# A change to a kernel

A Trainium2 kernel in Tile. Each change is traced through the code before it is run; then its result is given, and at the end why.

## The inputs

From the reference program:

~~~python
D_MODEL = 1024
BATCH = 1
SEQ = 512
DEPTH = 1
N_HEADS = 16
N_KV_HEADS = 2
GROUP = N_HEADS // N_KV_HEADS
HEAD_DIM = 64
WINDOW = 128
BLOCK = 128
ATTN_SCALE = 1.0 / math.sqrt(HEAD_DIM)
NEG_INF = -1e30
POOL_WINDOWS = (2, 4, 8, 16)
N_POOL_GROUPS = len(POOL_WINDOWS)
POOL_GROUP = 128
POOL_W = N_POOL_GROUPS * POOL_GROUP
Q_W = N_HEADS * HEAD_DIM
KV_W = N_KV_HEADS * HEAD_DIM
IN_W = Q_W + 2 * KV_W + POOL_W + 2 * D_MODEL
SPLITS = (Q_W, Q_W + KV_W, Q_W + 2 * KV_W, Q_W + 2 * KV_W + POOL_W, Q_W + 2 * KV_W + POOL_W + D_MODEL)
PEER_HEADS = 8
N_KEYS = 128
N_EXPERTS = N_KEYS * N_KEYS
D_KEY = 256
D_HALF = D_KEY // 2
PEER_TOPK = 16
PEER_CHUNK = 128
EPS = 1e-5
MIX_WIDTH = D_MODEL
ATTN_WIDTH = MIX_WIDTH // 2
ATTN_HEADS = ATTN_WIDTH // HEAD_DIM
SGU_WIDTH = MIX_WIDTH - ATTN_WIDTH
SGU_GROUP_DIM = 64
SGU_GROUPS = SGU_WIDTH // SGU_GROUP_DIM
SGU_CHUNK = 128
DILATED_PATTERNS = ((128, 1), (512, 4), (2048, 16))
BLOCK_Q = 128
ROPE_THETA = 500000.0
def setup_inputs(seed=0):
    out = dict(first_inputs(seed))
    for name, value in second_inputs(seed + 1).items():
        if name != "x":
            out[name + "_2"] = value
    return out
def setup_inputs(seed=0):
    import zlib
    import numpy as np
    out = dict(_drawn_inputs(seed))
    spreads = {}
    factors = {'attn_sinks': 5.386, 'sgu_ln_gain_2': 6.123, 'sgu_ln_bias_2': 33.727}
    for name, (base, spread) in spreads.items():
        noise = np.random.default_rng([zlib.crc32(name.encode()), seed]).standard_normal(out[name].shape)
        drawn = base * np.exp(spread * noise) if base else spread * noise
        out[name] = __import__('jax').numpy.asarray(drawn.astype(out[name].dtype))
    for name, factor in factors.items():
        out[name] = (out[name] * factor).astype(out[name].dtype)
    return out
~~~

## The kernel

This version passes the check below. Parts that the changes do not touch are left out, as marked.

~~~python
from contextlib import ExitStack
import numpy as np
import concourse.bass as bass
import concourse.tile as tile
from concourse import mybir
from concourse._compat import with_exitstack
F32 = mybir.dt.float32
F32R = mybir.dt.float32r
BF16 = mybir.dt.bfloat16
I32 = mybir.dt.int32
U32 = mybir.dt.uint32
AF = mybir.ActivationFunctionType
OP = mybir.AluOpType
AX = mybir.AxisListType
PSUM = bass.MemoryType.PSUM
S = 512
D = 1024
NT = S // 128
ND = D // 128
NEG = -1e30
NPARK = 68
NLEAD = 3
GATH = (0, 1, 2, 2)
PARKS = ((), (2, 2), (2, 2), (2, 2))
OGV = ((), (0, 2), (0, 2), (0, 2))
INV_FREQ = [1.0, 0.1939227432012558, 0.03760603070259094, 0.007292664609849453,
            0.0014142135623842478, 0.00027424818836152554, 5.3182957344688475e-05, 1.0313385246263351e-05]
TWO_PI = [6.28125, 0.0019378662109375, -2.562999725341797e-06, 3.968374517882012e-09]
PI_LO = 3.1415925
def row_bcast(ap, n):
    return bass.AP(tensor=ap.tensor, offset=ap.offset, ap=[[0, 128], [1, n]])
@with_exitstack
def body(ctx: ExitStack, tc: tile.TileContext, A: dict, out: bass.AP):
    nc = tc.nc
    V, SC, PE, GP, SY = nc.vector, nc.scalar, nc.tensor, nc.gpsimd, nc.sync
    const = ctx.enter_context(tc.tile_pool(name="const", bufs=1, reuse_waits="tile"))
    sm = ctx.enter_context(tc.tile_pool(name="sm", bufs=8, reuse_waits="tile"))
    ident = const.tile([128, 128], F32, name="ident")
    b_in = const.tile([128, 30], F32, name="b_in")
    pool_scale = const.tile([128, 4], F32, name="pool_scale")
    eps = const.tile([128, 2], F32, name="eps")
    V.memset(eps[:, 0:1], 1e-5)
    V.memset(eps[:, 1:2], 1e-6)
    def sqrt_ahead(after):
        w = sm.tile([128, 1], F32, name="warm", bufs=1)
        SC.activation(w, after, AF.Square)
        SC.activation(w, w, AF.Sqrt)
    sqrt_ahead(eps[:, 0:1])
    gn = ctx.enter_context(tc.tile_pool(name="gn", bufs=2, reuse_waits="tile"))
    def gain(name):
        g = gn.tile([128, D], F32, name="gain", tag="gain")
        SY.dma_start(g, row_bcast(A[name], D))
        return g
    def f(ap):
        return ap.bitcast(F32)
    def rstd_newton(var, which):
        w = sm.tile([128, 4], F32, name="nw")
        x, y, a, r = [w[:, k:k + 1] for k in range(4)]
        V.tensor_scalar(x, var, (1e-5, 1e-6)[which], None, op0=OP.add)
        V.tensor_scalar(a.bitcast(U32), x.bitcast(U32), 1, None, op0=OP.logical_shift_right)
        V.tensor_scalar(y.bitcast(U32), a.bitcast(U32), -1.0, 1597463007.0, op0=OP.mult, op1=OP.add)
        for c in (-3.0, -12.0, -768.0):
            V.scalar_tensor_tensor(a, x, y, y, op0=OP.mult, op1=OP.mult)
            V.scalar_tensor_tensor(y, a, c, y, op0=OP.add, op1=OP.mult)
        V.tensor_scalar(r, y, -1.0 / 8192.0, None, op0=OP.mult)
        return r
    def rstd_of(ss, n, which):
        sd = sm.tile([128, 1], F32, name="sd")
        SC.activation(sd, ss, AF.Sqrt, bias=eps[:, which:which + 1], scale=1.0 / n)
        r = sm.tile([128, 1], F32, name="rs")
        V.reciprocal(r, sd)
        return r
    def sumsq(junk_pool, x, n, scale=1.0):
        junk = junk_pool.tile([128, n], BF16, name="junk", tag="junk", bufs=1)
        ss = sm.tile([128, 1], F32, name="ss")
        SC.activation(junk, x, AF.Square, scale=scale, accum_out=ss)
        return ss
    def split_psum(ps, hi, lo, scale=None):
        if scale is None:
            SC.activation(hi, ps, AF.Copy)
            V.tensor_tensor(lo, ps, f(hi), op=OP.subtract)
        else:
            SC.activation(hi, ps, AF.Copy, scale=scale)
            V.scalar_tensor_tensor(lo, ps, scale, f(hi), op0=OP.mult, op1=OP.subtract)
    wps = []
    def wload(src, shape):
        pool = wps[-1]
        raw = pool.tile(shape, F32, name="wraw", tag="wraw", bufs=3)
        SY.dma_start(raw, src)
        hi = pool.tile(shape, F32R, name="whi", tag="whi")
        SC.activation(hi, raw, AF.Copy)
        lo = pool.tile(shape, F32R, name="wlo", tag="wlo")
        V.tensor_tensor(lo, raw, f(hi), op=OP.subtract)
        return hi, lo
    def mm3(ps, ah, al, bh, bl, start, stop):
        PE.matmul(ps, lhsT=ah, rhs=bh, start=start, stop=False)
        PE.matmul(ps, lhsT=ah, rhs=bl, start=False, stop=False)
        PE.matmul(ps, lhsT=al, rhs=bh, start=False, stop=stop)
    def to_feature(pst, xs_of, hi, lo, tiles=range(NT), nd=ND):
        for t in tiles:
            xs = xs_of(t)
            sl = slice(t * 128, (t + 1) * 128)
            for c in range(nd // 4):
                ps = pst.tile([128, 4, 128], F32, name="tr", tag="tr")
                for k in range(4):
                    d = 4 * c + k
                    PE.transpose(ps[:, k, :], xs[:, d * 128:(d + 1) * 128], ident)
                split_psum(ps, hi[:, 4 * c:4 * c + 4, sl], lo[:, 4 * c:4 * c + 4, sl])
    def fm_block(ps, wh, wl, xh, xl, nk):
        for k in range(nk):
            mm3(ps, wh[:, k, :], wl[:, k, :], xh[:, k, :], xl[:, k, :], k == 0, k == nk - 1)
    def halves(mm_pool, srcs, xh, xl, fill, parts=(0, 1)):
        ws = [wload(src, [128, ND, 128]) for src in srcs]
        pss = [mm_pool.tile([128, S], F32, name="mm", tag="mm") for _ in srcs]
        for part in parts:
            sl = slice(part * 256, part * 256 + 256)
            if part == parts[1]:
                fill()
            for (wh, wl), ps in zip(ws, pss):
                fm_block(ps[:, sl], wh, wl, xh[:, :, sl], xl[:, :, sl], ND)
        return pss
    def whole(x):
        return lambda k, sl: x[:, k, sl]
    def token_major(pools, wname, cols, nk, xh, xl, sink, lead=1, group=2, order=range(NT)):
        for n, c in enumerate(cols):
            pss = {t: p.tile([128, 512], F32, name="mm", tag="mm") for t, p in zip(order, pools)}
            kp0 = 0
            while kp0 < nk // 2:
                size = lead if n == 0 and kp0 == 0 else 1
                if kp0 + group >= nk // 2:
                    size = group
                kps = range(kp0, min(kp0 + size, nk // 2))
                ws = {kp: wload(A[wname][c, kp], [128, 2, 512]) for kp in kps}
                for t in order:
                    sl = slice(t * 128, (t + 1) * 128)
                    for kp in kps:
                        wh, wl = ws[kp]
                        for kk in range(2):
                            k = 2 * kp + kk
                            mm3(pss[t], xh(k, sl), xl(k, sl), wh[:, kk, :], wl[:, kk, :],
# ... lines 141 to 144 left out
    with ExitStack() as st:
        wps.append(st.enter_context(tc.tile_pool(name="wpa", bufs=3, reuse_waits="tile")))
        ft = st.enter_context(tc.tile_pool(name="ft", bufs=2, reuse_waits="tile"))
        zq = st.enter_context(tc.tile_pool(name="zq", bufs=1, reuse_waits="tile"))
        sgp = st.enter_context(tc.tile_pool(name="sgp", bufs=1, reuse_waits="tile"))
        pmm = st.enter_context(tc.tile_pool(name="pmm", bufs=3, space=PSUM, reuse_waits="tile"))
        pst = st.enter_context(tc.tile_pool(name="pst", bufs=2, space=PSUM, reuse_waits="tile"))
        xh = ft.tile([128, ND, S], F32R, name="xh", tag="fh")
        xl = ft.tile([128, ND, S], F32R, name="xl", tag="fl")
        poh = zq.tile([128, 4, S], F32R, name="poh")
        pol = zq.tile([128, 4, S], F32R, name="pol")
        first = {}
        with ExitStack() as s1:
            wk = s1.enter_context(tc.tile_pool(name="wkn", bufs=2, reuse_waits="tile"))
            xts = []
            for t in range(NT):
                xt = wk.tile([128, D], F32, name="xt", bufs=4)
# ... lines 162 to 166 left out
            def xs_of(t):
                xt = xts[t]
                r = rstd_of(sumsq(wk, xt, D), D, 0)
                xs = wk.tile([128, D], F32, name="xs")
                V.scalar_tensor_tensor(xs, xt, r, g_mix, op0=OP.mult, op1=OP.mult)
                return xs
# ... lines 173 to 177 left out
        def zblock(blk):
            if blk in first:
                return first.pop(blk)
            wh, wl = wload(A["w_in"][blk], [128, ND, 128])
            ps = pmm.tile([128, S], F32, name="mm", tag="mm")
            fm_block(ps, wh, wl, xh, xl, ND)
            return ps
        with ExitStack() as s1:
            psc = s1.enter_context(tc.tile_pool(name="psc", bufs=1, space=PSUM, reuse_waits="tile"))
            zp = s1.enter_context(tc.tile_pool(name="zp", bufs=1, reuse_waits="tile"))
            mask = zp.tile([128, 256], F32, name="mask")
            SY.dma_start(mask, A["mask_swa"])
            sink = zp.tile([128, 16], F32, name="sink")
            SY.dma_start(sink, row_bcast(A["attn_sinks"], 16))
            recip = zp.tile([128, 4, 16], F32, name="recip")
            SY.dma_start(recip, A["pool_recip"])
            qT = zp.tile([128, 8, S], F32, name="qT")
            kT = zp.tile([128, S], F32, name="kT")
            vT = zp.tile([128, S], F32, name="vT")
            vtok = zp.tile([128, NT, 128], F32, name="vtok")
# ... lines 198 to 204 left out
            tps = pst.tile([128, 4, 128], F32, name="tr", tag="tr")
# ... lines 206 to 208 left out
            with ExitStack() as s2:
                wk = s2.enter_context(tc.tile_pool(name="wkp", bufs=2, reuse_waits="tile"))
                wgr = wk.tile([128, 4, 128], F32, name="wgr", bufs=1)
                SY.dma_start(wgr, A["w_pool_grp"])
                wgh = wk.tile([128, 4, 128], F32R, name="wgh", bufs=1)
                wgl = wk.tile([128, 4, 128], F32R, name="wgl", bufs=1)
                split_psum(wgr, wgh, wgl)
                for j in range(4):
                    ps = zblock(10 + j)
                    p = wk.tile([128, 16 + S], F32, name="pz")
# ... lines 219 to 221 left out
                    for lv in range(j + 1):
                        nx = wk.tile([128, 16 + S], F32, name="pw")
# ... lines 224 to 226 left out
                    ad = wk.tile([128, S], F32, name="pad", bufs=1)
# ... lines 228 to 230 left out
                    ah = wk.tile([128, S], F32R, name="pah", bufs=1)
                    al = wk.tile([128, S], F32R, name="pal", bufs=1)
                    split_psum(ad, ah, al)
                    ps = psc.tile([128, S], F32, name="sc", tag="sc", bufs=2)
                    mm3(ps, wgh[:, j, :], wgl[:, j, :], ah, al, True, True)
                    split_psum(ps, poh[:, j, :], pol[:, j, :], pool_scale[:, j:j + 1])
            att = s1.enter_context(tc.tile_pool(name="att", bufs=2, reuse_waits="tile"))
            oh = ft.tile([128, ND, S], F32R, name="oh", tag="fh")
            ol = ft.tile([128, ND, S], F32R, name="ol", tag="fl")
            for i in range(NT):
                nk = 1 if i == 0 else 2
                k0 = (i + 1 - nk) * 128
                o = att.tile([128, D], F32, name="otok", bufs=1)
                for g in range(2):
                    sl = slice(64 * g, 64 * g + 64)
                    mx = sm.tile([128, 8], F32, name="mx")
                    sb = att.tile([128, 8, 256], F32, name="sb")
                    for h in range(8):
                        if h % 2 == 0:
                            sp2 = psc.tile([128, 2, 256], F32, name="sc", tag="sc", bufs=2)
# ... lines 251 to 257 left out
                    m = sm.tile([128, 8], F32, name="m")
                    V.tensor_tensor(m, mx, sk, op=OP.max)
                    es = sm.tile([128, 8], F32, name="es")
                    V.tensor_tensor(es, sk, m, op=OP.subtract)
                    SC.activation(es, es, AF.Exp)
                    nm = sm.tile([128, 8], F32, name="nm")
                    V.tensor_scalar(nm, m, -1.0, None, op0=OP.mult)
                    sums = sm.tile([128, 8], F32, name="sums")
# ... lines 266 to 270 left out
                    po = psc.tile([128, 8, 64], F32, name="pv", tag="pv")
                    for hp in range(4):
                        tp = pst.tile([128, 4, 128], F32, name="tr", tag="tr")
                        pt = att.tile([128, 4, 128], F32, name="pt")
# ... lines 275 to 291 left out
                for c in range(2):
                    tp = pst.tile([128, 4, 128], F32, name="tr", tag="tr")
# ... lines 294 to 298 left out
            for c in range(8):
                for w in range(2):
                    blk = 14 + 8 * w + c
                    ps = zblock(blk)
                    s_ = sgp.tile([128, S], F32, name=f"sg{w}{c}")
                    SC.activation(s_, ps, AF.Sigmoid, bias=b_in[:, blk:blk + 1])
                    gates.append(s_)
        resid = ctx.enter_context(tc.tile_pool(name="resid", bufs=1, side="right", reuse_waits="tile"))
        hres = resid.tile([128, NT, D], F32, name="hres")
        for t in range(NT):
            SY.dma_start(hres[:, t, :], A["x"][t * 128:(t + 1) * 128, :])
        with ExitStack() as s1:
            pmx = s1.enter_context(tc.tile_pool(name="pmx", bufs=2, space=PSUM, reuse_waits="tile"))
            mh = ft.tile([128, ND, S], F32R, name="mh", tag="fh")
            ml = ft.tile([128, ND, S], F32R, name="ml", tag="fl")
            for c in range(8):
                sg = gates[2 * c:2 * c + 2]
                wh, wl = wload(A["w_attn_up"][c], [128, ND, 128])
                ps = pmm.tile([128, S], F32, name="mm", tag="mm")
                fm_block(ps, wh, wl, oh, ol, ND)
                V.tensor_tensor(sg[0], sg[0], ps, op=OP.mult)
                wh, wl = wload(A["w_pool_up"][c], [128, 4, 128])
                ps = pmm.tile([128, S], F32, name="mm", tag="mm")
                fm_block(ps, wh, wl, poh, pol, 4)
                V.tensor_tensor(sg[1], sg[1], ps, op=OP.mult)
                V.tensor_tensor(sg[0], sg[0], sg[1], op=OP.add)
                split_psum(sg[0], mh[:, c, :], ml[:, c, :])
            def to_h(c, t, ps):
                sl = slice(c * 512, (c + 1) * 512)
                V.tensor_tensor(hres[:, t, sl], hres[:, t, sl], ps, op=OP.add)
            sqrt_ahead(sg[0][:, 0:1])
            token_major([pmm] * 3 + [pmx], "w_o", range(2), ND, whole(mh), whole(ml), to_h)
    with ExitStack() as st:
        wp = st.enter_context(tc.tile_pool(name="wpb", bufs=4, reuse_waits="tile"))
        wps.append(wp)
        keep = st.enter_context(tc.tile_pool(name="keep", bufs=1, reuse_waits="tile"))
        dram = st.enter_context(tc.tile_pool(name="dram", bufs=1, space=bass.MemoryType.DRAM))
        hp = st.enter_context(tc.tile_pool(name="hp", bufs=4, reuse_waits="tile"))
        gt = st.enter_context(tc.tile_pool(name="gt", bufs=4, reuse_waits="tile"))
        psh = st.enter_context(tc.tile_pool(name="psh", bufs=2, space=PSUM, reuse_waits="tile"))
        TD = S - 128
        TG = 16
        NG = TD // TG
        wdr = dram.tile([NG, 128, 128, TG], F32, name="wdr")
        park = dram.tile([max(NPARK, 1), 128, TD], F32, name="park")
        gff = gain("g_ffn")
        io = keep.tile([128, 128], F32, name="io")
        SY.dma_start(io, row_bcast(A["iota"], 128))
        xtok = keep.tile([128, D], F32, name="xtok")
        ix = keep.tile([128, 128], I32, name="ix")
        gw0 = keep.tile([128, 128], F32, name="gw0")
        xh = keep.tile([128, ND, S], F32R, name="x2h")
        xl = keep.tile([128, ND, S], F32R, name="x2l")
        mix = ExitStack()
        pmm = mix.enter_context(tc.tile_pool(name="pmm2", bufs=2, space=PSUM, reuse_waits="tile"))
        with ExitStack() as s1:
            wk = s1.enter_context(tc.tile_pool(name="wk2", bufs=2, reuse_waits="tile"))
            pst = s1.enter_context(tc.tile_pool(name="pst2", bufs=2, space=PSUM, reuse_waits="tile"))
            def xs_of(t):
                xt = hres[:, t, :]
                r = rstd_of(sumsq(wk, xt, D), D, 0)
                xs = xtok if t == 0 else wk.tile([128, D], F32, name="xs")
                V.scalar_tensor_tensor(xs, xt, r, gff, op0=OP.mult, op1=OP.mult)
                return xs
            to_feature(pst, xs_of, xh, xl, (0, 1))
            first = halves(pmm, [A["w_query"][0], A["w_query"][1]], xh, xl,
                           lambda: to_feature(pst, xs_of, xh, xl, (2, 3)))
        def h_block(n):
            uh, ul = wload(A["u_cols"][n], [128, ND, 128])
            ps = psh.tile([128, TD], F32, name="hps", tag="hps")
            fm_block(ps, uh, ul, xh[:, :, 128:], xl[:, :, 128:], ND)
            hg = hp.tile([128, TD], F32, name="hg", tag="hg")
            SC.activation(hg, ps, AF.Gelu)
            return hg
        def park_blocks():
            for n in range(NPARK):
                SY.dma_start(park[n], h_block(NLEAD + n))
                yield
        def gather_steps():
            a = keep.tile([128, 128], F32, name="ga")
            for h in range(8):
                hs = slice(16 * h, 16 * h + 16)
                for s_ in range(16 * h, 16 * h + 16):
                    u = gt.tile([128, D], F32, name="gu", tag="gu")
                    GP.indirect_dma_start(out=u, out_offset=None, in_=A["u_experts"],
                                          in_offset=bass.IndirectOffsetOnAxis(ap=ix[:, s_:s_ + 1], axis=0))
                    V.tensor_tensor_reduce(out=u, in0=u, in1=xtok, scale=1.0, scalar=0.0,
                                           op0=OP.mult, op1=OP.add, accum_out=a[:, s_:s_ + 1])
                    yield
                SC.activation(a[:, hs], a[:, hs], AF.Gelu)
                V.tensor_tensor(a[:, hs], a[:, hs], gw0[:, hs], op=OP.mult)
                for s_ in range(16 * h, 16 * h + 16):
                    v = gt.tile([128, D], F32, name="gv", tag="gu")
                    GP.indirect_dma_start(out=v, out_offset=None, in_=A["v_experts"],
                                          in_offset=bass.IndirectOffsetOnAxis(ap=ix[:, s_:s_ + 1], axis=0))
                    V.scalar_tensor_tensor(hres[:, 0, :], v, a[:, s_:s_ + 1], hres[:, 0, :],
                                           op0=OP.mult, op1=OP.add)
                    yield
        parks = park_blocks()
        gathers = gather_steps()
        def spread(gen, n):
            for _ in range(n):
                next(gen, None)
        with mix as s1:
            rt = s1.enter_context(tc.tile_pool(name="rt", bufs=1, reuse_waits="tile"))
            psc = s1.enter_context(tc.tile_pool(name="psc2", bufs=2, space=PSUM, reuse_waits="tile"))
            psw = s1.enter_context(tc.tile_pool(name="psw", bufs=2, space=PSUM, reuse_waits="tile"))
            sv = rt.tile([128, NT, 16, 16], F32, name="sv")
            si = rt.tile([128, NT, 16, 16], U32, name="si")
            fv = rt.tile([128, NT, 8, 16], F32, name="fv")
            fi = rt.tile([128, NT, 8, 16], U32, name="fi")
            def top16(vals, idx, src, work):
                V.max(vals[:, 0:8], src)
                V.max_index(idx[:, 0:8], vals[:, 0:8], src)
                V.match_replace(work, vals[:, 0:8], src, -3.0e38)
                V.max(vals[:, 8:16], work)
                V.max_index(idx[:, 8:16], vals[:, 8:16], work)
            for hp_ in range(16):
                if hp_ < len(first):
                    ps = first[hp_]
                else:
                    wh, wl = wload(A["w_query"][hp_], [128, ND, 128])
                    ps = pmm.tile([128, S], F32, name="mm", tag="mm")
                    fm_block(ps, wh, wl, xh, xl, ND)
                q2 = rt.tile([128, S], F32, name="q2", bufs=2)
                SC.activation(q2, ps, AF.Copy)
                sk = rt.tile([128, 128], F32, name="sk", bufs=2)
                SY.dma_start(sk, A["sub_keys"][hp_])
                ps = psc.tile([128, NT, 128], F32, name="sc", tag="sc")
                for t in range(NT):
                    PE.matmul(ps[:, t, :], lhsT=q2[:, t * 128:(t + 1) * 128], rhs=sk)
                sc = rt.tile([128, NT, 128], F32, name="rsc", bufs=3)
                SC.activation(sc, ps, AF.Copy)
                if hp_ % 2:
                    spread(parks, 1)
                for t in range(NT):
                    tmp = rt.tile([128, 128], F32, name="rtmp", bufs=2)
                    top16(sv[:, t, hp_, :], si[:, t, hp_, :], sc[:, t, :], tmp)
                if hp_ % 2 == 0:
                    continue
                h = hp_ // 2
                cand = rt.tile([128, NT, 112], F32, name="cand", bufs=2)
                V.tensor_tensor(cand[:, :, 0:64].rearrange("p t (a b) -> p t a b", b=16),
                                sv[:, :, hp_ - 1, 0:4, None].to_broadcast([128, NT, 4, 16]),
                                sv[:, :, hp_, None, :].to_broadcast([128, NT, 4, 16]), op=OP.add)
                V.tensor_tensor(cand[:, :, 64:112].rearrange("p t (a b) -> p t a b", b=4),
                                sv[:, :, hp_ - 1, 4:16, None].to_broadcast([128, NT, 12, 4]),
                                sv[:, :, hp_, None, 0:4].to_broadcast([128, NT, 12, 4]), op=OP.add)
                for t in range(NT):
                    ctmp = rt.tile([128, 112], F32, name="ctmp", bufs=2)
                    top16(fv[:, t, h, :], fi[:, t, h, :], cand[:, t, :], ctmp)
            def decode(t):
                sif = rt.tile([128, 16, 16], BF16, name="sif", bufs=2)
                V.tensor_copy(sif, si[:, t])
                fif = fi[:, t].rearrange("p h s -> p (h s)")
                over = rt.tile([128, 128], U32, name="over")
                V.tensor_scalar(over, fif, 64.0, -64.0, op0=OP.max, op1=OP.add)
                V.tensor_scalar(over, over, 2, None, op0=OP.logical_shift_right)
                V.scalar_tensor_tensor(fif, over, 12.0, fif, op0=OP.mult, op1=OP.add)
                sel = []
                for w in range(2):
                    spread(parks, 1)
                    ab = rt.tile([128, 128], U32, name=f"ab{w}")
                    if w == 0:
                        V.tensor_scalar(ab, fif, 4, None, op0=OP.logical_shift_right)
                    else:
                        V.tensor_scalar(ab, fif, 15, None, op0=OP.bitwise_and)
                    abf = rt.tile([128, 128], F32, name=f"abf{w}")
                    V.tensor_copy(abf, ab)
                    eq = rt.tile([128, 8, 16, 16], BF16, name="eq", bufs=2)
                    eqf = eq.rearrange("p h s a -> p (h s) a")
                    V.tensor_tensor(eqf, abf[:, :, None].to_broadcast([128, 128, 16]),
                                    io[:, None, 0:16].to_broadcast([128, 128, 16]), op=OP.is_equal)
                    src = sif.rearrange("p (h w) a -> p h w a", w=2)[:, :, w, None, :].to_broadcast([128, 8, 16, 16])
                    V.tensor_tensor(eq, eq, src, op=OP.mult)
                    for half in (8, 4, 2):
                        V.tensor_tensor(eqf[:, :, 0:half], eqf[:, :, 0:half], eqf[:, :, half:2 * half], op=OP.add)
                    sl_ = rt.tile([128, 128], F32, name=f"sel{w}")
                    V.tensor_tensor(sl_, eqf[:, :, 0], eqf[:, :, 1], op=OP.add)
                    sel.append(sl_)
                gw = gw0 if t == 0 else rt.tile([128, 128], F32, name="gw")
                g3 = gw.rearrange("p (h s) -> p h s", h=8)
                V.tensor_tensor(g3, fv[:, t], fv[:, t, :, 0:1].to_broadcast([128, 8, 16]), op=OP.subtract)
                SC.activation(gw, gw, AF.Exp)
                gs = sm.tile([128, 8], F32, name="gs")
                V.tensor_reduce(gs, g3, axis=AX.X, op=OP.add)
                V.reciprocal(gs, gs)
                V.tensor_tensor(g3, g3, gs[:, :, None].to_broadcast([128, 8, 16]), op=OP.mult)
                if t == 0:
                    ixf = rt.tile([128, 128], F32, name="ixf")
                    V.scalar_tensor_tensor(ixf, sel[0], 128.0, sel[1], op0=OP.mult, op1=OP.add)
                    V.tensor_copy(ix, ixf)
                    return None
                tp = psw.tile([128, 4, 128], F32, name="wps", tag="wps")
                for k, y in enumerate((sel[0], sel[1], gw)):
                    PE.transpose(tp[:, k, :], y, ident)
                sT = rt.tile([128, 3, 128], F32, name="sT", bufs=2)
                SC.activation(sT, tp[:, 0:3, :], AF.Copy)
                nT = rt.tile([128, 3, 128], F32, name="nT", bufs=2)
                SC.activation(nT, tp[:, 0:3, :], AF.Copy, scale=-1.0)
                return sT, nT
            def gate_matrix(t, sT, nT):
                for q in range(128 // TG):
                    stg = rt.tile([128, 128, TG], F32, name="stg", bufs=2)
                    for c in range(TG // 8):
                        t8 = q * TG + 8 * c
                        oj = rt.tile([128, 8, 128], F32, name="oj", bufs=2)
                        V.tensor_tensor(oj, io[:, None, :].to_broadcast([128, 8, 128]),
                                        sT[:, 1, t8:t8 + 8, None].to_broadcast([128, 8, 128]), op=OP.is_equal)
                        for e in range(2):
                            ps = psw.tile([128, 4, 128], F32, name="wps", tag="wps")
                            for k in range(4):
                                tok = t8 + 4 * e + k
                                og = rt.tile([128, 128], F32, name="og", bufs=4)
                                if k in OGV[t]:
                                    V.tensor_scalar(og, io, sT[:, 0, tok:tok + 1], sT[:, 2, tok:tok + 1],
                                                    op0=OP.is_equal, op1=OP.mult)
                                else:
                                    SC.activation(og, io, AF.Abs, bias=nT[:, 0, tok:tok + 1])
                                    SC.activation(og, og, AF.Relu, scale=nT[:, 2, tok:tok + 1],
                                                  bias=sT[:, 2, tok:tok + 1])
                                PE.matmul(ps[:, k, :], lhsT=oj[:, 4 * e + k, :], rhs=og)
                            o = 8 * c + 4 * e
                            SC.activation(stg[:, :, o:o + 4].rearrange("p i t -> p t i"), ps, AF.Copy)
                    SY.dma_start(wdr[(t - 1) * (128 // TG) + q], stg)
                    spread(parks, PARKS[t][q % 2])
                    spread(gathers, GATH[t])
            decode(0)
            ahead = {1: decode(1)}
            for t in range(1, NT):
                if t + 1 < NT:
                    ahead[t + 1] = decode(t + 1)
                gate_matrix(t, *ahead.pop(t))
            spread(parks, NPARK)
        dn = st.enter_context(tc.tile_pool(name="dn", bufs=2, reuse_waits="tile"))
        wd = st.enter_context(tc.tile_pool(name="wd", bufs=3, reuse_waits="tile"))
        psa = st.enter_context(tc.tile_pool(name="psa", bufs=1, space=PSUM, reuse_waits="tile"))
        acc = [[psa.tile([128, 512], F32, name=f"acc{t}{c}") for c in range(2)] for t in range(3)]
        def parked(n):
            return NLEAD <= n < NLEAD + NPARK
        raws, spl, hgs, hws, wts = {}, {}, {}, {}, {}
        def dload(kind, n):
            if n >= 128:
                return
            if kind == "u":
                if parked(n):
                    hg = hp.tile([128, TD], F32, name="hg", tag="hg")
                    SY.dma_start(hg, park[n - NLEAD])
                    hgs[n] = hg
                    return
                pool, src = wp, A["u_cols"][n].rearrange("p k j -> p (k j)")
            else:
                pool, src = wd, A["v_experts"][n * 128:(n + 1) * 128, :]
            raw = pool.tile([128, D], F32, name="wraw", tag="wraw", bufs=3)
            SY.dma_start(raw, src)
            raws[kind, n] = raw
        def dsplit(kind, n):
            if n >= 128 or (kind == "u" and parked(n)):
                return
            pool = wp if kind == "u" else wd
            raw = raws.pop((kind, n))
            hi = pool.tile([128, D], F32R, name="whi", tag="whi")
            SC.activation(hi, raw, AF.Copy)
            lo = pool.tile([128, D], F32R, name="wlo", tag="wlo")
            V.tensor_tensor(lo, raw, f(hi), op=OP.subtract)
            spl[kind, n] = hi, lo
        def wtile(g):
            if g < 16:
                wt = dn.tile([128, NG, 8, TG], F32, name="wt")
                SY.dma_start(wt, wdr[:, :, 8 * g:8 * g + 8, :].rearrange("g j i t -> j g i t"))
                wts[g] = wt
        def h_stage(n):
            if n >= 128:
                return
            if not parked(n):
                uh, ul = [y.rearrange("p (k j) -> p k j", k=ND) for y in spl.pop(("u", n))]
                ps = psh.tile([128, TD], F32, name="hps", tag="hps")
                fm_block(ps, uh, ul, xh[:, :, 128:], xl[:, :, 128:], ND)
                hg = hp.tile([128, TD], F32, name="hg", tag="hg")
                SC.activation(hg, ps, AF.Gelu)
            else:
                hg = hgs.pop(n)
            hw = dn.tile([128, TD], F32, name="hw")
            V.tensor_tensor(hw.rearrange("p (g t) -> p g t", g=NG), hg.rearrange("p (g t) -> p g t", g=NG),
                            wts[n // 8][:, :, n % 8, :], op=OP.mult)
            hh = dn.tile([128, TD], F32R, name="hh", bufs=4)
            hl = dn.tile([128, TD], F32R, name="hl", bufs=4)
            split_psum(hw, hh, hl)
            hws[n] = hh, hl
        tail = {}
        def v_stage(n):
            hh, hl = hws.pop(n)
            vh, vl = spl.pop(("v", n))
            if n >= 125:
                tail[n] = hh, hl, vh, vl
            for t in range(3 if n < 125 else 0):
                sl = slice(t * 128, (t + 1) * 128)
                for c in range(2):
                    cs = slice(c * 512, (c + 1) * 512)
                    mm3(acc[t][c], hh[:, sl], hl[:, sl], vh[:, cs], vl[:, cs], n == 0, n == 127)
        with tc.manual_schedule():
            for m in range(NLEAD):
                dload("u", m)
            wtile(0)
            for m in range(3):
                dload("v", m)
            dload("u", NLEAD)
            for m in range(NLEAD):
                dsplit("u", m)
            for m in range(2):
                dsplit("v", m)
            for m in range(NLEAD):
                h_stage(m)
            done = 0
            for n in range(128):
                if n % 8 == 0:
                    wtile(n // 8 + 1)
                dload("v", n + 3)
                if n + 3 > NLEAD:
                    dload("u", n + 3)
                if n + 2 >= NLEAD:
                    dsplit("u", n + 2)
                dsplit("v", n + 2)
                want = int(min(n + 1, 71) * 1.1 + max(n - 70, 0) * 2.5)
                spread(gathers, (want - done) // 2)
                if n + 1 >= NLEAD:
                    h_stage(n + 1)
                v_stage(n)
                spread(gathers, want - done - (want - done) // 2)
                done = want
            for t in range(3):
                sl = slice(t * 128, (t + 1) * 128)
                for n in range(125, 128):
                    hh, hl, vh, vl = tail[n]
                    for c in range(2):
                        cs = slice(c * 512, (c + 1) * 512)
                        mm3(acc[t][c], hh[:, sl], hl[:, sl], vh[:, cs], vl[:, cs], False, n == 127)
            spread(gathers, 256)
        for t in range(3):
            for c in range(2):
                cs = slice(c * 512, (c + 1) * 512)
                V.tensor_tensor(hres[:, t + 1, cs], hres[:, t + 1, cs], acc[t][c], op=OP.add)
    with ExitStack() as st:
        wps.append(st.enter_context(tc.tile_pool(name="wpc", bufs=4, reuse_waits="tile")))
        def xs_norm(wk, t, g):
            xt = hres[:, t, :]
            r = rstd_of(sumsq(wk, xt, D), D, 1)
            xs = wk.tile([128, D], F32, name="xs")
            V.scalar_tensor_tensor(xs, xt, r, g, op0=OP.mult, op1=OP.mult)
            return xs
        with ExitStack() as s2:
            ft = s2.enter_context(tc.tile_pool(name="ft3", bufs=1, side="right", reuse_waits="tile"))
            tk = s2.enter_context(tc.tile_pool(name="tk3", bufs=1, side="right", reuse_waits="tile"))
            wk = s2.enter_context(tc.tile_pool(name="wk3", bufs=2, side="right", reuse_waits="tile"))
            pmm = s2.enter_context(tc.tile_pool(name="pmm3", bufs=4, space=PSUM, reuse_waits="tile"))
            pst = s2.enter_context(tc.tile_pool(name="pst3", bufs=2, space=PSUM, reuse_waits="tile"))
            psc = s2.enter_context(tc.tile_pool(name="psc3", bufs=1, space=PSUM, reuse_waits="tile"))
            mask = tk.tile([128, 512], F32, name="mask_d")
            SY.dma_start(mask, A["mask_dil"])
            wsT = tk.tile([128, 8, 128], F32, name="wsT")
# ... lines 659 to 661 left out
            bsp = tk.tile([128, 8], F32, name="bsp")
            SY.dma_start(bsp, A["b_sp"])
            pos_i = tk.tile([128, NT], I32, name="pos_i")
            SY.dma_start(pos_i, A["positions"])
            pos = tk.tile([128, NT], F32, name="pos")
            V.tensor_copy(pos, pos_i)
            ang = tk.tile([128, NT, 8], F32, name="ang")
            for j in range(8):
                V.tensor_scalar(ang[:, :, j], pos, INV_FREQ[j], None, op0=OP.mult)
            kk = tk.tile([128, NT, 8], F32, name="kk")
# ... lines 672 to 677 left out
            sin = tk.tile([128, NT, 1, 8], F32, name="sin")
            cos = tk.tile([128, NT, 1, 8], F32, name="cos")
            SC.activation(sin[:, :, 0, :], ang, AF.Sin)
            an = tk.tile([128, NT, 8], F32, name="an")
# ... lines 682 to 685 left out
            xh = ft.tile([128, ND, S], F32R, name="x3h", tag="xh")
            xl = ft.tile([128, ND, S], F32R, name="x3l", tag="xl")
            with tc.tile_pool(name="wkx", bufs=2, reuse_waits="tile") as wkx:
                gfin = gain("ln_final_g")
                gpre = gain("g_pre2")
                def xs_final(t):
                    xt = hres[:, t, :]
                    r = rstd_of(sumsq(wkx, xt, D), D, 0)
                    V.scalar_tensor_tensor(xt, xt, r, gfin, op0=OP.mult, op1=OP.mult)
                    return xs_norm(wkx, t, gpre)
                to_feature(pst, xs_final, xh, xl)
            gln = gain("g_ln2")
            qk_T = [tk.tile([128, 4, S], F32, name=f"qkT{w}", tag=f"qkT{w}") for w in range(2)]
            va = tk.tile([128, NT, 512], F32, name="va")
            gu = tk.tile([128, NT, 512], F32, name="gu")
            gv = tk.tile([128, NT, 512], F32, name="gv")
            s3 = s2.enter_context(ExitStack())
            att = s3.enter_context(tc.tile_pool(name="att3", bufs=2, reuse_waits="tile"))
            def proj(c, t, ps):
                if c < 2:
                    q = wk.tile([128, 8, 64], F32, name="qtok", tag="qtok")
# ... lines 707 to 711 left out
                    r1 = wk.tile([128, 8, 8], F32, name="r1", bufs=1)
                    r2 = wk.tile([128, 8, 8], F32, name="r2", bufs=1)
                    r3 = wk.tile([128, 8, 8], F32, name="r3", bufs=1)
                    r4 = wk.tile([128, 8, 8], F32, name="r4", bufs=1)
# ... lines 716 to 721 left out
                    tp = pst.tile([128, 4, 128], F32, name="tr", tag="tr")
# ... lines 723 to 732 left out
                else:
                    y = gv[:, t, :]
                    SC.activation(y, ps, AF.Gelu)
                    st_ = sm.tile([128, 6], F32, name="bst")
                    V.bn_stats(st_, y)
                    ag = sm.tile([128, 2], F32, name="bag")
# ... lines 739 to 744 left out
            ch = [ft.tile([128, 4, S], F32R, name="ca")]
            cl = [ft.tile([128, 4, S], F32R, name="cb")]
            gcat = gain("g_cat2")
            def half_feature(y, t, k0):
                xs = wk.tile([128, 512], F32, name="xs2", tag="qtok")
                if k0 == 0:
                    r = rstd_newton(sumsq(wk, y, 512, 512 ** -0.5), 1)
                else:
                    r = rstd_of(sumsq(wk, y, 512), 512, 1)
                V.scalar_tensor_tensor(xs, y, r, gcat[:, k0 * 128:k0 * 128 + 512], op0=OP.mult, op1=OP.mult)
                ps = pst.tile([128, 4, 128], F32, name="tr", tag="tr")
                for k in range(4):
                    PE.transpose(ps[:, k, :], xs[:, k * 128:(k + 1) * 128], ident)
                sl = slice(t * 128, (t + 1) * 128)
                split_psum(ps, ch[k0 // 4][:, :, sl], cl[k0 // 4][:, :, sl])
            def scores(t):
                N = (t + 1) * 128
                sb = att.tile([128, 8, 512 if t % 2 else 384], F32, name="sb", tag=f"sb{t % 2}", bufs=1)
                mx = sm.tile([128, 8], F32, name="mx")
                for h in range(8):
                    sl = slice(64 * (h % 2), 64 * (h % 2) + 64)
                    sp = psc.tile([128, 512], F32, name="sc", tag="sc")
# ... lines 767 to 769 left out
                nm = sm.tile([128, 8], F32, name="nm")
                V.tensor_scalar(nm, mx, -1.0, None, op0=OP.mult)
                sums = sm.tile([128, 8], F32, name="sums")
# ... lines 773 to 777 left out
            def values(t, sb, sums):
                nk = t + 1
                o = att.tile([128, 512], F32, name="otok", bufs=1)
                po = psc.tile([128, 8, 64], F32, name="pv", tag="pv")
                for h in range(8):
                    tp = pst.tile([128, 4, 128], F32, name="tr", tag="tr")
                    for k in range(nk):
                        PE.transpose(tp[:, k, :], sb[:, h, k * 128:(k + 1) * 128], ident)
                    pt = att.tile([128, 4, 128], F32, name="pt")
# ... lines 787 to 796 left out
            def spatial():
                for g in range(8):
                    ps = psc.tile([128, NT, 64], F32, name="sc", tag="sc")
                    sl = slice(64 * g, 64 * g + 64)
                    PE.matmul(ps, lhsT=wsT[:, g, :], rhs=gv[:, :, sl])
                    SC.activation(gv[:, :, sl], ps, AF.Identity, bias=bsp[:, g:g + 1])
# ... lines 803 to 813 left out
            ch.append(tk.tile([128, 4, S], F32R, name="cc", tag="qkT0"))
            cl.append(tk.tile([128, 4, S], F32R, name="cd", tag="qkT1"))
# ... lines 816 to 819 left out
            yt = ft.tile([128, NT, D], F32, name="yt", tag="xh")
            x4 = st.enter_context(tc.tile_pool(name="x4", bufs=1, reuse_waits="tile"))
            x4h = x4.tile([128, ND, S], F32R, name="x4h", tag="x4h")
            x4l = x4.tile([128, ND, S], F32R, name="x4l")
            def to_y(c, t, ps):
                SC.activation(yt[:, t, c * 512:(c + 1) * 512], ps, AF.Copy)
                if c == 1:
                    r = rstd_of(sumsq(wk, yt[:, t, :], D), D, 1)
                    V.scalar_tensor_tensor(yt[:, t, :], yt[:, t, :], r, gpm, op0=OP.mult, op1=OP.mult)
                    V.tensor_tensor(hres[:, t, :], hres[:, t, :], yt[:, t, :], op=OP.add)
                    r = rstd_of(sumsq(wk, hres[:, t, :], D), D, 1)
                    V.scalar_tensor_tensor(yt[:, t, :], hres[:, t, :], r, gpf, op0=OP.mult, op1=OP.mult)
                    if t > 1:
                        to_feature(pst, lambda t: yt[:, t, :], x4h, x4l, (t,))
# ... lines 834 to 836 left out
            sg01 = gn.tile([128, 2, S], F32, name="sg01", tag="gain")
# ... lines 838 to 840 left out
        with ExitStack() as s2:
            wk = s2.enter_context(tc.tile_pool(name="wk4", bufs=2, reuse_waits="tile"))
            ft = s2.enter_context(tc.tile_pool(name="ft4", bufs=1, reuse_waits="tile"))
            pmm = s2.enter_context(tc.tile_pool(name="pmm4", bufs=8, space=PSUM, reuse_waits="tile"))
            def fblock(w, c):
                wh, wl = wload(A[w][c], [128, ND, 128])
                ps = pmm.tile([128, S], F32, name="mm", tag="mm")
                fm_block(ps, wh, wl, x4h, x4l, ND)
                return ps
            gpf = gain("post_ffn")
            fh = ft.tile([128, 22, S], F32R, name="fh")
            fl = ft.tile([128, 22, S], F32R, name="fl")
            for c in range(22):
                if c < 2:
                    sg = sg01[:, c, :]
                else:
                    ps = fblock("w_gate", c)
                    sg = wk.tile([128, S], F32, name="sg")
# ... lines 859 to 862 left out
            yf = x4.tile([128, NT, D], F32, name="yf", tag="x4h")
            def to_f(c, t, ps):
                SC.activation(yf[:, t, c * 512:(c + 1) * 512], ps, AF.Copy)
                if c == 1:
                    r = rstd_of(sumsq(wk, yf[:, t, :], D), D, 1)
                    V.scalar_tensor_tensor(yf[:, t, :], yf[:, t, :], r, gpf, op0=OP.mult, op1=OP.mult)
                    V.tensor_tensor(yf[:, t, :], yf[:, t, :], hres[:, t, :], op=OP.add)
                    SY.dma_start(out[t * 128:(t + 1) * 128, :], yf[:, t, :])
            token_major([pmm] * 4, "w_down", range(2), 22, whole(fh), whole(fl), to_f)
def _cols(w):
    k, n = w.shape
    return np.ascontiguousarray(w.reshape(k // 128, 128, n // 128, 128).transpose(2, 1, 0, 3))
def _rows(w):
    k, n = w.shape
    return np.ascontiguousarray(w.reshape(k // 256, 2, 128, n // 512, 512).transpose(3, 0, 2, 1, 4))
def _part(v):
    return np.ascontiguousarray(v.reshape(-1, 128).T)
def prepare(I):
    I = {k: np.asarray(v) for k, v in I.items()}
    A = {}
# ... lines 883 to 927 left out
def kernel(**inputs):
# ... lines 929 to 932 left out
    for name, a in prepare(inputs).items():
        arrays[f"in_{name}_dram"] = a
        aps[name] = nc.dram_tensor(f"in_{name}_dram", a.shape, mybir.dt.from_np(a.dtype), kind="ExternalInput").ap()
    out = nc.dram_tensor("out_0_dram", (S, D), F32, kind="ExternalOutput").ap()
# ... lines 937 to 941 left out
~~~

## The check

Each version is built for the chip and then run in the instruction-level simulator with its race detector on. The run must end, and the outputs must be finite and agree with the reference within bounds. A version can fail by a data race, a semaphore race, a deadlock, NaN or inf, wrong values, a read of memory that it has not written, or a refusal by the build. The simulator fills memory that was never written with NaN and refuses most reads of bytes that still belong to an earlier tile. Tile gives a tile its slot at its first write; tiles of one tag take their slots in the order in which the code first writes them, while other ready work may be reordered; a deadlock over slots is found when the kernel is built.

## Change 1, to the kernel above

~~~diff
--- before.py
+++ after.py
@@ -22,6 +22,8 @@
 NLEAD = 3
 GATH = (0, 1, 2, 2)
 PARKS = ((), (2, 2), (2, 2), (2, 2))
+PARKQ = (1, 1)
+DECODE = {(1, 1): 0, (1, 4): 2, (2, 3): 3}
 OGV = ((), (0, 2), (0, 2), (0, 2))
 INV_FREQ = [1.0, 0.1939227432012558, 0.03760603070259094, 0.007292664609849453,
             0.0014142135623842478, 0.00027424818836152554, 5.3182957344688475e-05, 1.0313385246263351e-05]
@@ -429,8 +431,7 @@
                     PE.matmul(ps[:, t, :], lhsT=q2[:, t * 128:(t + 1) * 128], rhs=sk)
                 sc = rt.tile([128, NT, 128], F32, name="rsc", bufs=3)
                 SC.activation(sc, ps, AF.Copy)
-                if hp_ % 2:
-                    spread(parks, 1)
+                spread(parks, PARKQ[hp_ % 2])
                 for t in range(NT):
                     tmp = rt.tile([128, 128], F32, name="rtmp", bufs=2)
                     top16(sv[:, t, hp_, :], si[:, t, hp_, :], sc[:, t, :], tmp)
@@ -497,8 +498,8 @@
                 nT = rt.tile([128, 3, 128], F32, name="nT", bufs=2)
                 SC.activation(nT, tp[:, 0:3, :], AF.Copy, scale=-1.0)
                 return sT, nT
-            def gate_matrix(t, sT, nT):
-                for q in range(128 // TG):
+            def gate_matrix(t, q, sT, nT):
+                if 1:
                     stg = rt.tile([128, 128, TG], F32, name="stg", bufs=2)
                     for c in range(TG // 8):
                         t8 = q * TG + 8 * c
@@ -523,12 +524,13 @@
                     SY.dma_start(wdr[(t - 1) * (128 // TG) + q], stg)
                     spread(parks, PARKS[t][q % 2])
                     spread(gathers, GATH[t])
-            decode(0)
             ahead = {1: decode(1)}
             for t in range(1, NT):
-                if t + 1 < NT:
-                    ahead[t + 1] = decode(t + 1)
-                gate_matrix(t, *ahead.pop(t))
+                for q in range(128 // TG):
+                    if (t, q) in DECODE:
+                        n = DECODE[t, q]
+                        ahead[n] = decode(n)
+                    gate_matrix(t, q, *ahead[t])
             spread(parks, NPARK)
         dn = st.enter_context(tc.tile_pool(name="dn", bufs=2, reuse_waits="tile"))
         wd = st.enter_context(tc.tile_pool(name="wd", bufs=3, reuse_waits="tile"))
~~~

### Trace

1. The diff in order.
 - Constants: `PARKQ = (1, 1)` and `DECODE = {(1, 1): 0, (1, 4): 2, (2, 3): 3}` are added.
 - Routing loop: `spread(parks, PARKQ[hp_ % 2])` runs in all 16 trips instead of the 8 odd ones. It touches tags `wraw`, `whi`, `wlo`, `hps`, `hg` and the DRAM tile `park`.
 - `gate_matrix(t, q, sT, nT)` now does one `q` per call. It touches `stg`, `oj`, `og`, `wps`, `wdr`, and keeps `spread(parks, ...)` and `spread(gathers, GATH[t])` at its end.
 - Driver: the leading `decode(0)` is gone. Decodes run before chosen `(t, q)` pairs, and `ahead.pop(t)` becomes `ahead[t]`. It touches `ix`, `gw0`, `sT`, `nT`, `sif`, `over`, `ab`, `eq`, `sel`, `gw`, `ixf`.

2. Parking count. The routing loop takes 16 steps. Each decode takes 2 (one per `w`), and four decodes take 8. The gate calls take 24 times 2, which is 48. The sum is 72 against `NPARK = 68`. The excess calls go through `next(gen, None)` on an exhausted generator, which returns None. The old total was 8 + 8 + 48 = 64, with 4 left to `spread(parks, NPARK)`. Each `n` in `range(NPARK)` still writes `park[n]` once, in order, from `h_block(NLEAD + n)`. Coverage is complete.

3. Can the extra park step in an even trip lock a slot? At trip 0, `ps = first[0]` has been read into `q2`, `psc` has been read into `rsc`, and then `h_block(3)` loads `wraw`, writes `whi`/`wlo`, fills one of two `hps` slots and writes one of four `hg` slots. `SY.dma_start(park[n], ...)` is the last reader of `hg`. At trip 2, `wload(A["w_query"][2])` completes its `fm_block` before the next `h_block` asks for weights. `first` holds two `pmm` banks through trip 1, while `h_block` uses `psh`, a different pool. No held tile waits on a later one, so this closes.

4. The `gate_matrix` body. `if 1:` replaces the loop, and `q` comes from the caller. For t=1, q=0 the store goes to `wdr[0]`; for t=1, q=7 to `wdr[7]`; for t=2, q=3 to `wdr[11]`; for t=3, q=7 to `wdr[23]`. `NG = 384 // 16 = 24`, so all 24 groups are written. `t8` at q=7, c=1 is 120, and the slice 120:128 fits `sT`.

5. Lifetime of `sT`/`nT` with `bufs=2`. `decode(1)` takes the first slot, and `decode(0)` returns before either tile exists. `decode(2)` at (1,4) takes the second slot. `decode(3)` at (2,3) needs the first slot again, and its last reader is `gate_matrix(1, 7, ...)`, traced before (2,0). `ahead[2]` is then still live in the second slot. `ahead[t]` finds key 1 from the start, key 2 from (1,4) and key 3 from (2,3). `ahead[0] = None` is never unpacked, since `t` starts at 1. This closes.

6. Single-buffer tiles of `decode`: `over`, `ab0`, `ab1`, `abf0`, `abf1`, `sel0`, `sel1`, `gw`, `ixf`. At (1,1), `decode(0)` rewrites `sel0`, whose earlier version was read by `PE.transpose(tp[:, k, :], y, ident)` in `decode(1)`, traced earlier. `psw` has two slots; `decode(2)` asks for one between two gate calls, when each earlier `wps` already has its reader. Nothing holds a `wps` across the call. `fi[:, t]` is adjusted in place once per `t`, so moving the calls does not adjust it twice.

7. Now the tiles `decode(0)` produces for others. `ix` is declared as `ix = keep.tile([128, 128], I32, name="ix")`, and its only printed writer is `V.tensor_copy(ix, ixf)` under `if t == 0`. `gw0` is written there too, through `g3` and `SC.activation(gw, gw, AF.Exp)`. The readers are in `gather_steps`: `in_offset=bass.IndirectOffsetOnAxis(ap=ix[:, s_:s_ + 1], axis=0)` and the `gw0[:, hs]` multiply. Does any reader come earlier in trace order than the writer now?

8. The first trips by hand.
 - Before the loop, `decode(1)` runs. Neither `ix` nor `gw0` is touched, because `gw` comes from `rt` when `t` is 1.
 - t=1, q=0: is `(1, 0)` in `DECODE`? The keys are (1,1), (1,4) and (2,3), so no decode runs. `gate_matrix(1, 0, *ahead[1])` follows, ending in `spread(parks, PARKS[1][0])` and `spread(gathers, GATH[1])`.
 - `GATH = (0, 1, 2, 2)`, so `GATH[1]` is 1 and one gather step runs. It starts the generator: `a` is created, h=0, s_=0, and `GP.indirect_dma_start` takes its row indices from `ix[:, 0:1]`.
 - t=1, q=1: `(1, 1)` is a key with value 0, and only here does `decode(0)` write `ix`.

9. Does something else order that first read behind the write? Dependencies are recorded as instructions are traced. A read traced before the write becomes something the write must follow, not the reverse. The scheduler may reorder ready work, but it cannot turn this into a read of the later value. In the earlier driver `decode(0)` stood before every `gate_matrix`, so removing that line removed the order. At the read, `ix` has had no first write and thus no slot; if storage were there, it would hold fill rather than expert numbers. This is a read of unwritten memory.

10. Remaining gather consumers. Steps 1 to 7 run at (1,1) through (1,7), after `decode(0)`, and read valid `ix` columns. The `gw0` multiply comes when the generator resumes for its 17th step. Eight steps are taken in t=1 and two per call in t=2, so the 17th falls at (2,4), well after (1,1). `xtok` was written by `xs_of(0)`. Only column 0 of `ix` is read too early. Its effect, if execution got that far, would be a bad row in `u` and a bad `a[:, 0:1]`, or an index out of bounds.

11. Weighing. The parking count, `wdr` indices, `sT` rotation and `psw` slots close. The early read of `ix[:, 0:1]` at (1,0) is certain on every schedule, since it is fixed by trace order, and it is met before any output exists. Wrong values would only be its downstream effect, and no race is involved, because the later write is ordered behind the read. The forecast is a failure by a read of memory that was never written, reported either when the tile without a slot is read or when the gather runs.

Verdict before the run: it reads memory that it has not written, or goes out of bounds (chance of passing: 3 in 100).

### Result

The version failed with a data race.

~~~text
RaceCondition: Single-core race (core 0)
READ(ix_2811) without proper synchronization with prior op WRITE(mh_2079) which is Activation instruction #199, but this READ is only synchronized with Activation instructions through #195.
Prior Instruction I-2464 : ACT Activation wait:S[DVE_49]>=271 out=[dt.float32r@mh_2079_set+3072:[[4096, 128], [1, 512]]] in=[dt.float32@sg06_1964_set:[[512, 128], [1, 512]], 0, 1, 0] func=ActivationFunctionType.Copy  update:S[Activation_49]++1
Current Instruction I-5049 :  PL DMACopy wait:S[PE_49]>=1411 out=[dt.float32@gu_5046_set:[[1024, 128], [1, 1024]]] in=[dt.float32@in_u_experts_dram_set:[[1024, 16384], [1, 1024]], dt.int32@ix_2811_set:[[128, 128], [1, 1]], R[Pool_last_index_5047]] queue=qPoolDynamic mode=Copy oob_is_err=True cce_op=AluOpType.bypass single_packet=False ant_dge_precooked=False  update:S[DMASW0_49]+=16
~~~

## Trying a fix

Steps 8 and 9 locate it: I-5049 gathers gu_5046 through ix_2811 before `decode(0)`; the unordered earlier write is I-2464 into mh_2079, Activation #199 against #195, so it surfaces as a race. `decode(0)` must precede the first gather; key (1, 0) does that, still after `decode(1)`.

~~~diff
--- before.py
+++ after.py
@@ -24,5 +24,5 @@
 PARKS = ((), (2, 2), (2, 2), (2, 2))
 PARKQ = (1, 1)
-DECODE = {(1, 1): 0, (1, 4): 2, (2, 3): 3}
+DECODE = {(1, 0): 0, (1, 4): 2, (2, 3): 3}
 OGV = ((), (0, 2), (0, 2), (0, 2))
 INV_FREQ = [1.0, 0.1939227432012558, 0.03760603070259094, 0.007292664609849453,
~~~

With key (1, 0), `decode(0)` writes `ix` and `gw0` before the first `spread(gathers, GATH[t])`, so every gather waits for a real write. Counts stay at 72 park requests for 68 blocks and 40 early gathers; no tile or buffer is added. `decode(0)` takes no `sT`, `nT` or `wps` slot. The remaining risk is a fault hidden behind the race, in the doubled routing parks or the later decodes, whose slots close on paper. Chance of passing: 91 in 100.

The patched version passed the check.

The run confirms that tracing `decode(0)` before the first gather removes the failure; the doubled routing parks and later decodes passed with it, though the patched version was not run on a chip. The patch cures the fault: the first gather now reads written indices. It gives up one part of the change, the first gate call ahead of `decode(0)`, and keeps `decode(0)` behind `decode(1)`.

## Why change 1 failed

Dependencies follow the order of the code: in straight code like this, with no manual dependency added, a read can wait for a write of its tile only if that write is traced before it. Before the change, the leading `decode(0)` wrote `ix` ahead of every gather and so gave the read a write to wait for. That first write itself waits for the last use of the tiles written earlier on its bytes. Without it ahead of the read, the read was ordered only behind Activation #195, short of #199, a write of `mh`, an old owner of those bytes from the closed pool `ft`. A chip would be harmed too: the gather would use bytes that are not expert numbers (not run).

The trace in hindsight. The forecast of an unwritten read or an index out of bounds named the wrong failure, though step 8 reached the faulty read. Step 9 said that `ix` "has had no first write and thus no slot; if storage were there, it would hold fill". The message sets the read of `ix` against a write of `mh`, so the read had storage, in bytes that an earlier tile wrote, and the second half did not hold. Its conclusion, "This is a read of unwritten memory", falls with it as the failure reported, though `ix` itself was indeed not yet written.

Step 11 added that "no race is involved, because the later write is ordered behind the read". Only the pair with the later write was considered; the earlier owners of the same bytes were never asked about. `ix` comes from `keep`, opened in the second `with ExitStack() as st:`, after the first block with `ft`, `zq` and `sgp` had closed. SBUF reused in this way can hold an old tile's data.

The counts of steps 2, 4 and 10 hold: 72 park calls from routing, decodes and gates against 68, `wdr` up to 23, the 17th gather step at (2,4). The patched version passed with all three unchanged.

To carry over. When a producer is moved past a consumer that a generator issues, find the first `next` that reads its tile. If that read precedes the tile's first write and the tile's bytes may have belonged to an earlier tile, weigh a race with the old owner as well as an unwritten read.
